# A change to a kernel

A Trainium2 kernel in raw Bass. Each change is traced through the code before it is run; then its result is given, and at the end why.

## The inputs

From the reference program:

~~~python
D_MODEL = 1024
BATCH = 1
SEQ = 256
DEPTH = 1
D_MIX = D_MODEL
D_MLSTM = D_MIX // 2
D_DIFF = D_MIX - D_MLSTM
ML_HEADS = 4
ML_HD = D_MLSTM // ML_HEADS
CONV_W = 4
CHUNK = 128
DA_HEADS = 4
DA_VD = D_DIFF // DA_HEADS
DA_QD = DA_VD // 2
Q_BLOCK = 128
REL_BUCKETS = 32
REL_MAX_DIST = 128
N_GROUPS = 4
EXP_PER_GROUP = 8
N_EXPERTS = N_GROUPS * EXP_PER_GROUP
TOP_K_FINE = 2
D_FF_EXP = 512
EPS = 1e-6
SUBLN_EPS = 1e-5
IN_COLS = 3 * D_MLSTM + 3 * D_DIFF
DEPTH_2 = 2
PLE_DIM = 256
D_FF = 2816
ROPE_THETA = 10000.0
RET_THETA = 10000.0
N_NORMS = 7
A_HEADS = 4
A_DK = 128
A_DV = 128
A_CHUNK = 64
B_Q_HEADS = 8
B_KV_HEADS = 2
B_HEAD_DIM = 64
B_WINDOW = 128
B_BLOCK = 128
C_HEADS = 4
C_DK = 256
C_DV = 512
C_CHUNK = 128
N_EVEN = (DEPTH_2 + 1) // 2
N_ODD = DEPTH_2 // 2
A_KW = A_HEADS * A_DK
A_VW = A_HEADS * A_DV
B_QW = B_Q_HEADS * B_HEAD_DIM
B_KW = B_KV_HEADS * B_HEAD_DIM
EVEN_IN = 2 * A_KW + 2 * A_VW + B_QW + 2 * B_KW
EVEN_OUT = A_VW + B_QW
C_KW = C_HEADS * C_DK
def setup_inputs(seed=0):
    out = dict(first_inputs(seed))
    for name, value in second_inputs(seed + 1).items():
        if name != "x":
            out[name + "_2"] = value
    return out
def setup_inputs(seed=0):
    import zlib
    import numpy as np
    out = dict(_drawn_inputs(seed))
    spreads = {}
    factors = {'b_rg': 3.401,
     'b_re': 3.521,
     'hgrn_lb_2': 6.872,
     'conv_b': 5.058,
     'm_norm_g': 3.312,
     'm_skip': 12.664,
     'da_norm_g': 2.976,
     'norm2_g': 2.815}
    for name, (base, spread) in spreads.items():
        noise = np.random.default_rng([zlib.crc32(name.encode()), seed]).standard_normal(out[name].shape)
        drawn = base * np.exp(spread * noise) if base else spread * noise
        out[name] = __import__('jax').numpy.asarray(drawn.astype(out[name].dtype))
    for name, factor in factors.items():
        out[name] = (out[name] * factor).astype(out[name].dtype)
    return out
~~~

## The kernel

This version passes the check below. Parts that the changes do not touch are left out, as marked.

~~~python
from contextlib import ExitStack
import numpy as np
import concourse.bass as bass
from concourse import mybir
ALU = mybir.AluOpType
ACT = mybir.ActivationFunctionType
F32 = mybir.dt.float32
F32R = mybir.dt.float32r
I32 = mybir.dt.int32
AX = mybir.AxisListType.X
P = 128
T = 256
NT = T // P
D = 1024
KC = D // P
UNIT = 2048
RING = 6
NH = 4
FF = 2816
FB = FF // 256
# ... lines 21 to 25 left out
EPS = 1e-6
# ... lines 27 to 81 left out
def two_block_kernel(nc, a, out):
    x_in = a["x"].rearrange("b (t p) d -> p (b t) d", p=P)
    out_v = out.rearrange("b (t p) d -> p (b t) d", p=P)
    scratch_dram = nc.dram_tensor("bias_rows", (NH, P, 384), F32, kind="Internal").ap()
    ctx = ExitStack()
    with ctx:
# ... lines 88 to 90 left out
        def sig(name):
            if name not in signals:
                signals[name] = ctx.enter_context(nc.semaphore(name))
            return signals[name]
        ring_at = (nc.sbuf_base + 31) // 32 * 32
        raw = sb("raw", [P, RING, UNIT])
        wl = nc.alloc_sbuf_tensor_at("wl", [P, RING, UNIT], F32R, offset=ring_at)
        wh = sb("wh", [P, RING, UNIT], F32R)
        mring = nc.alloc_sbuf_tensor_at("mring", [P, 2 * RING + 4, UNIT], F32, offset=ring_at)
        aa = sb("aa", [P, 16, 2, T], F32R)
        ah, al = aa[:, :, 0, :], aa[:, :, 1, :]
# ... lines 102 to 104 left out
        scr = sb("scr", [P, 2048])
        cA = sb("cA", [P, ALWAYS.shape[1]])
        cB = sb("cB", [P, SECOND.shape[1]])
        gb = sb("gb", [P, D])
        vrow = gb[:, 0:256]
        vcol = sb("vcol", [P, 256])
        sm = sb("sm", [P, 176])
        nrounds_i = sb("nrounds_i", [1, 8], I32)
        acc = ctx.enter_context(nc.psum_tensor("acc", [P, 4, 512], F32))
        pw = ctx.enter_context(nc.psum_tensor("pw", [P, 4, 512], F32))
        def two(ap):
            return ap.rearrange("p (c t) -> p c t", c=2)
        def cst(name):
            c0, n = COLS[name]
            if name in ALWAYS_NAMES:
                return cA[:, c0:c0 + n]
            return cB[:, c0:c0 + n]
        ident = cst("ident")
# ... lines 123 to 179 left out
        junk = arena[:, 4096:6144].rearrange("p (t d) -> p t d", t=NT)
        diag = arena[:, 6144:6400].rearrange("p (t n) -> p t n", t=NT)
        sg = arena[:, 0:2048].rearrange("p (t d) -> p t d", t=NT)
        pt = arena[:, 2048:2560].rearrange("p (t n) -> p t n", t=NT)
        pp = arena[:, 8192:10240].rearrange("p (t d) -> p t d", t=NT)
# ... lines 185 to 193 left out
        UB, n = {}, 0
# ... lines 195 to 208 left out
            def more(self, name, n=1):
                self.seen[name] = self.seen.get(name, 0) + n
                self.eng.wait_ge(sig(name), self.seen[name])
            def passed(self, name, n=1):
                self.seen[name] = self.seen.get(name, 0) + n
        @block.sync
        def _(sp):
# ... lines 216 to 293 left out
            for l in range(2):
# ... lines 295 to 299 left out
                for j in range(UB[(l, "mix_out")] - UB[(l, "mix_in")]):
                    load("b", UB[(l, "mix_in")] + j, cols_unit(w1, j * 256))
                for j in range(UB[(l, "ffn2")] - UB[(l, "mix_out")]):
                    load("b", UB[(l, "mix_out")] + j, rows_unit(w2, 2 * j if l else (2 * j + 4) % 8))
                ffn(l, 2)
# ... lines 305 to 313 stand in the diff
            def small(dst, src, name):
                pool.dma_start(dst, src, allow_slow_non_contiguous=True).then_inc(sig(name), 16)
            def gain(vec, offset):
                small(gb[:, :], bass.AP(vec.tensor, offset, [[0, P], [1, D]]), "gain_loaded")
# ... lines 318 to 377 left out
        def diff_out(w, mm, pe, h):
# ... lines 379 to 386 left out
            v0, v1 = vd[:, 0, h * P:(h + 1) * P], vd[:, 1, h * P:(h + 1) * P]
# ... lines 388 to 391 left out
        def _(pe):
# ... lines 393 to 395 left out
            def mm3(out, lh, ll, rh, rl, start, stop):
                mm(out, lh, rh, start, False)
                mm(out, lh, rl, False, False)
                return mm(out, ll, rh, False, stop)
            def unit_ready(ep, u, it=0, per=0):
                pe.wait_ge(sig(f"{ep}_lo"), per * it + (u + 1))
# ... lines 402 to 412 left out
            def pairs_of(ep, u, bank, it=0, per=0, arriving=False):
                unit_ready(ep, u, it, per)
                s = u % RING
                for m in range(2):
                    for k in range(KC):
                        if arriving and m == 0 and k != 1:
                            w.more("act_ready", 2 if k == 0 else 1)
                        c = k * 256 + m * P
                        mm(pw[:, bank + m, :], wh[:, s, c:c + P], aa[:, k, :, :].rearrange("p h t -> p (h t)"), k == 0, False)
                        last = mm(pw[:, bank + m, 0:T], wl[:, s, c:c + P], ah[:, k, :], False, k == KC - 1)
                return last
# ... lines 424 to 432 left out
            def rows(ep, u, chunk, start, stop, it=0, per=0, final=False, dst=acc, tile="first_tile"):
                unit_ready(ep, u, it, per)
                s = u % RING
                order = [(kk, t) for kk in range(2) for t in range(NT)]
                for kk, t in sorted(order, key=lambda a_: a_[1]) if final else order:
                    for half in range(2):
                        c = kk * D + half * 512
                        last = mm3(dst[:, 2 * t + half, :], ah[:, chunk + kk, t * P:(t + 1) * P],
                                   al[:, chunk + kk, t * P:(t + 1) * P], wh[:, s, c:c + 512], wl[:, s, c:c + 512],
                                   start and kk == 0, stop and kk == 1)
# ... lines 443 to 448 stand in the diff
                for c in range(KC):
                    for t in range(NT):
# ... lines 451 to 455 left out
            pe.sem_inc(sig("a_used"), RING)
            def zero(bank):
                return mm(bank.rearrange("p (a n) -> p a n", a=4), zr[:, :], zr[:, :].unsqueeze(1).broadcast_to([P, 4, P]), True, False)
# ... lines 459 to 622 left out
            def down(i):
                for j in range(2):
                    for e in range(2):
                        landed(8 + 2 * j + e, i)
                    for cc in range(2):
                        c = 2 * j + cc
                        for half in range(2):
                            for e in range(2):
                                n = 8 + 2 * j + e
                                slot = 2 * RING + n - 8 if isinstance(i, int) else M_SLOT[n]
                                wt = mring[:, slot, cc * D + half * 512:cc * D + (half + 1) * 512]
# ... lines 634 to 645 stand in the diff
                for t in range(NT):
                    pe.transpose(pw[:, 3, t * P:(t + 1) * P], sel[:, t, :, :].rearrange("p e s -> p (e s)"), ident)
# ... lines 648 to 680 left out
            with pe.Fori(0, nr * PAIRS + (PAIRS - 1)) as q:
# ... lines 682 to 696 stand in the diff
                                  x[:, t, c * P:(c + 1) * P], diag[:, t, :])
                        if t == NT - 1 and c % 2:
# ... lines 699 to 718 stand in the diff
                    for c in range(2):
# ... lines 720 to 727 stand in the diff
                w.more("x_ready")
# ... lines 729 to 742 stand in the diff
                for j in range(11):
# ... lines 744 to 752 left out
                    last.then_inc(sig("b_used"), 1)
# ... lines 754 to 809 left out
                for h in range(NH):
# ... lines 811 to 816 left out
                    v0, v1 = ia[:, 0, h * P:(h + 1) * P], ia[:, 1, h * P:(h + 1) * P]
# ... lines 818 to 822 left out
                o0 = UB[(0, "mix_out")]
                rows("b", o0, 4, True, False)
# ... lines 825 to 832 stand in the diff
                for j in range(24):
# ... lines 834 to 836 left out
                    last.then_inc(sig("b_used"), 1)
# ... lines 838 to 851 left out
                for h in range(NH):
# ... lines 853 to 858 left out
                    v0, v1 = vo[:, 0, h * 512:(h + 1) * 512], vo[:, 1, h * 512:(h + 1) * 512]
# ... lines 860 to 864 left out
                for c in range(16):
                    if c % 4 == 0:
                        w.more("heads_normed")
                    for t in range(NT):
# ... lines 869 to 871 left out
                        last = pe.transpose(pw[:, (c // 2) % 4, (c % 2) * T + t * P:(c % 2) * T + (t + 1) * P], src, ident)
# ... lines 873 to 881 stand in the diff
                    w.more("consts", 16)
# ... lines 883 to 887 left out
        def num_copy(w, act, h):
            w.more("heads_ready")
            src = pw[:, 2 + h % 2, 0:258].rearrange("p (t d) -> p t d", t=NT)
            act.activation(sm[:, 32:40].rearrange("p (t h) -> p t h", t=NT)[:, :, h:h + 1], src[:, :, P:P + 1],
                           ACT.Copy).then_inc(sig("den_copied"), 1)
# ... lines 893 to 895 left out
        def _(act):
            w = Waits(act)
            def split(ep, u, it=0, per=0):
                act.wait_ge(sig(f"{ep}_landed{u % RING}"), 16 * ((per // RING) * it + (u // RING + 1)))
                act.activation(wh[:, u % RING, :], raw[:, u % RING, :], ACT.Copy).then_inc(sig(f"{ep}_hi"), 1)
            def used(ep, u, it=0, per=0):
                act.wait_ge(sig(f"{ep}_used"), per * it + (u + 1 + RING))
            def rms(scale=1.0, bias=0.0, src=None, n=2):
                w.more("meansq_ready")
                act.activation(sm[:, 12:12 + n], sm[:, 10:10 + n] if src is None else src, ACT.Sqrt,
                               scale=scale, bias=bias).then_inc(sig("rms_ready"), 1)
# ... lines 907 to 919 left out
            def sqrt_table():
                act.activation(sm[:, 171:172], cst("tie")[:, 0:1], ACT.Sqrt)
# ... lines 922 to 989 left out
            for h in range(NH):
                w.more("exponents_ready", 2)
                for c in range(2):
                    k = 96 + 4 * (h % 2) + c
                    lo = dlog[h % 2]
                    act.activation(lo[:, c, 0:P], lo[:, c, 0:P], ACT.Exp, bias=sm[:, k:k + 1],
                                   accum_out=sm[:, k + 8:k + 9]).then_inc(sig("exponentials"), 1)
                    act.activation(lo[:, c, P:P + T], lo[:, c, P:P + T], ACT.Exp, bias=sm[:, k + 2:k + 3],
                                   accum_out=sm[:, k + 10:k + 11]).then_inc(sig("exponentials"), 1)
# ... lines 999 to 1005 left out
            for h in range(NH):
                act.activation(ah[:, 4 + h, :], pw[:, h // 2, (h % 2) * T:(h % 2 + 1) * T], ACT.Copy,
                               scale=sm[:, 93:94]).then_inc(sig("high"), 1)
# ... lines 1009 to 1029 left out
            def pair(i):
                for e in range(2):
                    act.wait_ge(sig("m_used"), i * PU + (4 * e + 4))
                    act.activation(gu, pw[:, (2, 0)[e], :], ACT.Copy).then_inc(sig("gu_ready"), 1)
                    if e == 1:
                        act.wait_ge(sig("gathered_low"), i + 2)
                        act.activation(xg_low, pw[:, 2, :], ACT.Copy).then_inc(sig("xg_ready"), 1)
# ... lines 1037 to 1040 left out
                for half in range(2):
                    act.activation(y_hi[:, half * 512:(half + 1) * 512], pw[:, 1 - half, :], ACT.Copy, scale=slot_gate).then_inc(sig("y_high"), 1)
            pair(0)
            with act.Fori(0, nr * PAIRS + (PAIRS - 1)) as q:
# ... lines 1045 to 1063 stand in the diff
                norm_in(lambda c: norm_col(l, 4 * (n - 1), c))
                def activate(par, it, b):
                    act.wait_ge(sig("ff_gate"), it * 2 + (done + b + 1))
                    g = scr[:, par * 512:(par + 1) * 512]
                    act.activation(g, g, ACT.Silu).then_inc(sig("ff_silu"), 1)
                    act.wait_ge(sig("ff_hid"), it * 2 + (done + b + 1))
# ... lines 1070 to 1134 stand in the diff
                trig(0)
                w.more("dve_result")
                act.activation(sm[:, 124:128], sm[:, 120:124], ACT.Sigmoid).then_inc(sig("act_result"), 1)
                def evac(j):
# ... lines 1139 to 1143 left out
                    elif j == 10:
                        act.activation(kb, src[:, 0:T], ACT.Copy).then_inc(sig("kb"), 1)
# ... lines 1146 to 1195 left out
            def odd():
# ... lines 1197 to 1213 left out
                o0 = UB[(1, "mix_out")]
                for j in range(4):
                    split("b", o0 + j)
                for h in range(NH):
# ... lines 1218 to 1223 left out
                    act.activation(sm[:, 144 + h:152:4], sm[:, 136 + h:144:4], ACT.Sqrt, scale=1.0 / 512,
                                   bias=eps_col(1.0)).then_inc(sig("act_result"), 1)
# ... lines 1226 to 1238 left out
        def _(dve):
            w = Waits(dve)
            def then(ins, name="dve_step", n=1):
                ins.then_inc(sig(name), 1)
                w.more(name, n)
            def split(ep, u, it=0, per=0):
                dve.wait_ge(sig(f"{ep}_hi"), per * it + (u + 1))
                dve.tensor_tensor(wl[:, u % RING, :], raw[:, u % RING, :], wh[:, u % RING, :].bitcast(F32),
                                  ALU.subtract).then_inc(sig(f"{ep}_lo"), 1)
            def mean_square(eps=EPS):
                for t in range(NT):
                    dve.tensor_tensor_reduce(scr[:, t * D:(t + 1) * D], x[:, t, :], x[:, t, :], 1.0 / D, eps,
                                             ALU.mult, ALU.add, sm[:, 10 + t:11 + t]).then_inc(sig("dve_step"), 1)
                w.more("dve_step", 2)
                dve.sem_inc(sig("meansq_ready"), 1)
# ... lines 1254 to 1319 left out
                dve.tensor_scalar(g_i, acc[0:NH, 0, 0:T], gbias[0:NH, 0:1], None, ALU.add).then_inc(sig("dve_step"), 1)
# ... lines 1321 to 1355 left out
                dve.tensor_scalar(e[:, 0:T], mrow, sm[:, 16 + h:17 + h], 0.0, ALU.subtract, ALU.max).then_inc(sig("dve_step"), 1)
# ... lines 1357 to 1369 left out
                dve.scalar_tensor_tensor(mw[h % 2], pw[:, h % 2, 0:384], P ** -0.5, e, ALU.mult, ALU.mult).then_inc(sig("dve_step"), 1)
# ... lines 1371 to 1410 left out
                dve.tensor_tensor(al[:, h, :], arena[:, F_C + h * T:F_C + (h + 1) * T], rd[:, h, :], ALU.subtract).then_inc(sig("act_ready"), 1)
# ... lines 1412 to 1419 left out
                    dve.scalar_tensor_tensor(lo[:, :, c0:c0 + n], b[:, :, c0:c0 + n], 64 ** -0.5, bias, ALU.mult, ALU.add).then_inc(sig("dve_step"), 1)
# ... lines 1421 to 1435 left out
                    dve.tensor_scalar(lo[:, 1, c0:c0 + n], lo[:, 1, c0:c0 + n], sm[:, 113 + 2 * t:114 + 2 * t], None, ALU.mult).then_inc(sig("dve_step"), 1)
# ... lines 1437 to 1464 left out
                dve.tensor_tensor(xt, xt, acc[:, 2 * t:2 * t + 2, :], ALU.add).then_inc(sig("x_new"), 1)
# ... lines 1466 to 1473 left out
            dve.sem_inc(sig("gain_free"), 1)
# ... lines 1475 to 1478 left out
                dve.tensor_tensor(lr[:, t, :], acc[:, 0, t * 36:(t + 1) * 36], br, ALU.add).then_inc(sig("dve_step"), 1)
# ... lines 1480 to 1531 left out
                dve.scalar_tensor_tensor(pos_all[:, t, 0:32], masks[:, t, :], -BIG, acc[:, 1, t * 32:(t + 1) * 32], ALU.mult, ALU.add).then_inc(sig("dve_step"), 1)
# ... lines 1533 to 1540 left out
                dve.tensor_scalar(pos_all[:, :, r * 32:(r + 1) * 32], pos_all[:, :, 0:32], -float(r * CAP), None, ALU.add).then_inc(sig("dve_step"), 1)
                dve.tensor_copy(gate_all[:, :, r * 32:(r + 1) * 32], gate_all[:, :, 0:32]).then_inc(sig("dve_step"), 1)
                dve.tensor_scalar(rt[:, 256 + r:257 + r], rt[:, 256:257], r * CAP + 0.5, None, ALU.is_gt).then_inc(sig("dve_step"), 1)
# ... lines 1544 to 1552 left out
            def pair(i):
# ... lines 1554 to 1566 left out
                for half in range(2):
                    dve.wait_ge(sig("y_high"), i * 2 + (half + 1))
                    dve.scalar_tensor_tensor(y_lo[:, half * 512:(half + 1) * 512], pw[:, 1 - half, :], slot_gate,
                                             y_hi[:, half * 512:(half + 1) * 512].bitcast(F32), ALU.mult, ALU.subtract).then_inc(sig("y_ready"), 1)
# ... lines 1571 to 1623 stand in the diff
                    dve.wait_ge(sig("b_used"), it * 6 + (u0 + (3 * b if b else 1) + RING))
                    dve.reduce_sum(two(g), pw[:, 0:2, :].rearrange("p m (h t) -> p m t h", h=2), AX).then_inc(sig("ff_gate"), 1)
                    dve.wait_ge(sig("b_used"), it * 6 + (u0 + (3 * b + 1 if b else 2) + RING))
                    dve.reduce_sum(two(hb), pw[:, 2:4, :].rearrange("p m (h t) -> p m t h", h=2), AX).then_inc(sig("ff_up"), 1)
                    dve.wait_ge(sig("ff_up"), it * 2 + (done + b + 1))
                    dve.wait_ge(sig("ff_silu"), it * 2 + (done + b + 1))
                    dve.tensor_tensor(hb, g, hb, ALU.mult).then_inc(sig("ff_hid"), 1)
# ... lines 1631 to 1665 stand in the diff
                w.more("pos", 32)
# ... lines 1667 to 1680 left out
            def even():
# ... lines 1682 to 1690 left out
                    dve.tensor_scalar(fk, fk, -1.0, 1.0, ALU.mult, ALU.add).then_inc(sig("dve_step"), 1)
# ... lines 1692 to 1701 left out
                    dve.tensor_tensor(qs, qs, eb, ALU.mult).then_inc(sig("dve_step"), 1)
                    dve.tensor_tensor(ks, ks, fk, ALU.mult).then_inc(sig("dve_step"), 1)
                    dve.tensor_tensor(kd, kd, fk, ALU.mult).then_inc(sig("dve_step"), 1)
# ... lines 1705 to 1710 left out
                    dve.tensor_tensor(far[2], kd4[:, :, 1, :], by(2), ALU.mult).then_inc(sig("dve_step"), 1)
                    dve.tensor_tensor(far[0], kd4[:, :, 0, :], by(1), ALU.mult).then_inc(sig("dve_step"), 1)
# ... lines 1713 to 1721 left out
                            dve.tensor_scalar(f, f, sm[:, 128 + h:129 + h], sm[:, 124 + h:125 + h], ALU.mult, ALU.add).then_inc(sig("dve_step"), 1)
# ... lines 1723 to 1730 left out
                _, _, cos, sin = rope[0]
# ... lines 1732 to 1737 left out
                dve.tensor_tensor(v4(tmp, 4), q_psum, over(sin, 4), ALU.mult).then_inc(sig("dve_step"), 1)
                dve.tensor_tensor(v4(qr, 4), v4(qb, 4), over(cos, 4), ALU.mult).then_inc(sig("dve_step"), 1)
                dve.tensor_tensor(v4(kr, 2), v4(acc[:, 2, :], 2), over(cos, 2), ALU.mult).then_inc(sig("dve_step"), 1)
                dve.tensor_tensor(v4(scr[:, 1024:1536], 2), v4(acc[:, 3, :], 2), over(sin, 2), ALU.mult).then_inc(sig("dve_step"), 1)
                w.more("dve_step", 4)
                dve.tensor_tensor(qr, qr, tmp, ALU.add).then_inc(sig("dve_step"), 1)
                dve.tensor_tensor(kr, kr, scr[:, 1024:1536], ALU.add).then_inc(sig("dve_step"), 1)
# ... lines 1745 to 1768 left out
                        dve.tensor_scalar(e, e, sm[:, k + 6 + t:k + 7 + t], None, ALU.mult).then_inc(sig("dve_step"), 1)
# ... lines 1770 to 1778 left out
                for h in range(NH):
# ... lines 1780 to 1783 left out
                    dve.sem_inc(sig("pairs_used"), 1)
                    dve.sem_inc(sig("weights_ready"), 1)
# ... lines 1786 to 1792 left out
                for h in range(NH):
# ... lines 1794 to 1800 stand in the diff
                dve.sem_inc(sig("pos_space"), 1)
                trig(1, cst("freq_c"))
                _, _, cos, sin = rope[1]
# ... lines 1804 to 1806 left out
                    dve.tensor_tensor(t1, x2, sin, ALU.mult).then_inc(sig("dve_step"), 1)
                    dve.tensor_tensor(t2, x1, sin, ALU.mult).then_inc(sig("dve_step"), 1)
                    w.more("dve_step", 2)
                    dve.tensor_tensor(x1, x1, cos, ALU.mult).then_inc(sig("dve_step"), 1)
                    dve.tensor_tensor(x2, x2, cos, ALU.mult).then_inc(sig("dve_step"), 1)
                    w.more("dve_step", 2)
                    dve.tensor_tensor(x1, x1, t1, ALU.subtract).then_inc(sig("dve_step"), 1)
                    dve.tensor_tensor(x2, x2, t2, ALU.add).then_inc(sig("dve_step"), 1)
# ... lines 1815 to 1822 left out
                o0 = UB[(1, "mix_out")]
# ... lines 1824 to 1830 left out
                    dve.tensor_tensor(wt[:, 0:T], pw[:, h % 2, 0:T], dec, ALU.mult).then_inc(sig("dve_step"), 1)
                    dve.tensor_tensor(wt[:, T:T + P], pw[:, h % 2, T:T + P], dec[:, 0:P], ALU.mult).then_inc(sig("dve_step"), 1)
# ... lines 1833 to 1835 left out
                def normed(h):
# ... lines 1837 to 1853 left out
                                                 ALU.mult, ALU.mult).then_inc(sig("ry"), 1)
# ... lines 1855 to 1867 stand in the diff
          "ple_w_proj_2", "ple_w_gate_2", "even_w_in_2", "even_w_out_2", "hgrn_lb_2", "hgrn_onorm_g_2", "attn_sinks_2",
# ... lines 1869 to 1883 left out
~~~

## The check

Each version is built for the chip and then run in the instruction-level simulator with its race detector on. The run must end, and the outputs must be finite and agree with the reference within bounds. A version can fail by a data race, a semaphore race, a deadlock, NaN or inf, wrong values, a read of memory that it has not written, or a refusal by the build. The simulator fills memory that was never written with NaN and refuses most reads of bytes that still belong to an earlier tile.

## Change 1, to the kernel above

~~~diff
--- before.py
+++ after.py
@@ -305,9 +305,12 @@
                 load("b", UB[(l, "ple_proj")], rows_unit(a["ple_w_proj_2"][l], 0))
                 for j in range(4):
                     load("b", UB[(l, "ple_gate")] + j, rows_unit(a["ple_w_gate_2"][l], 2 * j))
-            sp.wait_ge(sig("out_ready"), 1)
-            sp.dma_start(out_v, x[:, :, :]).then_inc(sig("out_stored"), 16)
-            sp.wait_ge(sig("out_stored"), 16)
+            for t in range(NT):
+                for half in range(2):
+                    sp.wait_ge(sig("out_ready"), 2 * t + half + 1)
+                    part = slice(half * 512, (half + 1) * 512)
+                    sp.dma_start(out_v[:, t, part], x[:, t, part]).then_inc(sig("out_stored"), 16)
+            sp.wait_ge(sig("out_stored"), 64)
         @block.gpsimd
         def _(pool):
             w = Waits(pool)
@@ -443,6 +446,24 @@
                     if final and (kk, t) == (1, 0):
                         last.then_inc(sig(tile), 1)
                 return last.then_inc(sig(f"{ep}_used"), 1)
+            def last_rows(ep, units, ready, tile="first_tile"):
+                for u, _ in units:
+                    unit_ready(ep, u)
+                for t in range(NT):
+                    for i, (u, chunk) in enumerate(units):
+                        if t == 0:
+                            ready(i)
+                        s = u % RING
+                        for kk in range(2):
+                            for half in range(2):
+                                c = kk * D + half * 512
+                                last = mm3(acc[:, 2 * t + half, :], ah[:, chunk + kk, t * P:(t + 1) * P],
+                                           al[:, chunk + kk, t * P:(t + 1) * P], wh[:, s, c:c + 512], wl[:, s, c:c + 512],
+                                           False, i == 1 and kk == 1)
+                        if t == 1:
+                            last.then_inc(sig(f"{ep}_used"), 1)
+                    if t == 0:
+                        last.then_inc(sig(tile), 1)
             def turn_tokens(src, name, xn_signals):
                 if xn_signals:
                     w.more(name, xn_signals)
@@ -634,12 +655,13 @@
                                 last = mm(pw[CAP * e:CAP * (e + 1), 1 - half, :], hid[:, e, c, :], wt, c == 0, c == 3)
                                 if cc == 1 and half == 1:
                                     last.then_inc(sig("m_used"), 1)
-            def scatter():
+            def scatter(final=False):
                 for t in range(NT):
                     for half in range(2):
                         for y in (y_hi, y_lo):
                             last = mm(acc[:, 2 * t + half, :], selT[:, t * P:(t + 1) * P], y[:, half * 512:(half + 1) * 512], False, False)
-                return last
+                    if final:
+                        last.then_inc(sig("scattered"), 1)
             def slots_turned(i):
                 pe.wait_ge(sig("gate_now"), i + 1)
                 pe.wait_ge(sig("sel_ready"), i + 1)
@@ -682,15 +704,15 @@
                 pair(q + 1)
             pairs = nr * PAIRS + PAIRS
             pe.wait_ge(sig("y_ready"), pairs * 2)
-            scatter().then_inc(sig("scattered"), 1)
+            scatter(True)
             pe.wait_ge(sig("m_used"), pairs * PU)
             pe.sem_inc(sig("b_used"), RING)
-            def keep_clock(n):
+            def keep_clock(n, bank):
                 for _ in range(n):
-                    zero(pw[:, 3, :])
-            def turn_normed(idle=19):
-                keep_clock(idle)
+                    zero(bank)
+            def turn_normed(idle=(0, 14)):
                 for t in range(NT):
+                    keep_clock(idle[t], acc[:, 0, :] if t else pw[:, 3, :])
                     w.more("diag_ready")
                     for c in range(KC):
                         last = mm(pw[:, c // 2, (c % 2) * T + t * P:(c % 2) * T + (t + 1) * P],
@@ -699,20 +721,25 @@
                             last.then_inc(sig("turned"), 1)
             def ffn(l, n, idx):
                 u0, done = UB[(l, f"ffn{n}")], idx * FB
-                turn_normed()
+                turn_normed((16, 10) if idx == 0 else (0, 14))
                 for b in range(4):
                     zero(acc[:, b, :])
                 pairs_of("b", u0, 0, arriving=True).then_inc(sig("b_used"), 1)
                 pairs_of("b", u0 + 1, 2).then_inc(sig("b_used"), 1)
-                with pe.Fori(0, 5) as it:
-                    for par in range(2):
-                        u = u0 + 2 + 3 * par
-                        pe.wait_ge(sig("ff_gate"), it * 2 + (done + par + 1))
-                        pairs_of("b", u, 0, it=it, per=6).then_inc(sig("b_used"), 1)
-                        pe.wait_ge(sig("ff_up"), it * 2 + (done + par + 1))
-                        pairs_of("b", u + 1, 2, it=it, per=6).then_inc(sig("b_used"), 1)
+                def step(it, par, last=False):
+                    u = u0 + 2 + 3 * par
+                    pe.wait_ge(sig("ff_gate"), it * 2 + (done + par + 1))
+                    pairs_of("b", u, 0, it=it, per=6).then_inc(sig("b_used"), 1)
+                    pe.wait_ge(sig("ff_up"), it * 2 + (done + par + 1))
+                    pairs_of("b", u + 1, 2, it=it, per=6).then_inc(sig("b_used"), 1)
+                    if not last:
                         pe.wait_ge(sig("ff_ready"), it * 2 + (done + par + 1))
                         rows("b", u + 2, 8 + 2 * par, False, False, it=it, per=6)
+                with pe.Fori(0, 4) as it:
+                    for par in range(2):
+                        step(it, par)
+                step(4, 0)
+                step(4, 1, last=True)
                 if n == 2:
                     w.more("p_loaded", 16)
                     pe.wait_ge(sig("ff_gate"), done + FB)
@@ -720,8 +747,7 @@
                         for t in range(NT):
                             last = pe.transpose(pw[:, 0, c * T + t * P:c * T + (t + 1) * P], pt[:, t, c * P:(c + 1) * P], ident)
                     last.then_inc(sig("p_turned"), 1)
-                pe.wait_ge(sig("ff_ready"), done + FB)
-                rows("b", u0 + 32, 8, False, True, final=True)
+                last_rows("b", ((u0 + 31, 10), (u0 + 32, 8)), lambda i: pe.wait_ge(sig("ff_ready"), done + FB - 1 + i))
             def ple(l):
                 w.more("act_ready")
                 rows("b", UB[(l, "ple_proj")], 12, True, True, final=True, dst=pw, tile="proj_tile")
@@ -729,14 +755,18 @@
                 for c in range(KC):
                     if c % 4 == 0:
                         w.more("pp_ready")
+                    if c == 6:
+                        w.more("pp_late")
                     for t in range(NT):
                         last = pe.transpose(pw[:, c // 2, (c % 2) * T + t * P:(c % 2) * T + (t + 1) * P],
                                             x[:, t, c * P:(c + 1) * P], ident)
                     if c % 2:
                         last.then_inc(sig("turned"), 1)
-                for j in range(4):
+                g0 = UB[(l, "ple_gate")]
+                for j in range(2):
                     w.more("act_ready", 2)
-                    rows("b", UB[(l, "ple_gate")] + j, 2 * j, j == 0, j == 3, final=j == 3)
+                    rows("b", g0 + j, 2 * j, j == 0, False)
+                last_rows("b", ((g0 + 2, 4), (g0 + 3, 6)), lambda i: w.more("act_ready", 2))
             def even():
                 u0 = UB[(0, "mix_in")]
                 turn_normed()
@@ -825,8 +855,7 @@
                 rows("b", o0 + 1, 6, False, False)
                 turn_heads(oh, pw[:, 0:2, :])
                 w.more("act_ready", 4)
-                rows("b", o0 + 2, 0, False, False)
-                rows("b", o0 + 3, 2, False, True, final=True)
+                last_rows("b", ((o0 + 2, 0), (o0 + 3, 2)), lambda i: None)
             def odd():
                 u0 = UB[(1, "mix_in")]
                 turn_normed()
@@ -873,9 +902,11 @@
                     if c % 2:
                         last.then_inc(sig("ro_turned"), 1)
                 w.passed("ry", 8)
-                for j in range(8):
+                o0 = UB[(1, "mix_out")]
+                for j in range(6):
                     w.more("act_ready")
-                    rows("b", UB[(1, "mix_out")] + j, 2 * j, j == 0, j == 7, final=j == 7)
+                    rows("b", o0 + j, 2 * j, j == 0, False)
+                last_rows("b", ((o0 + 6, 12), (o0 + 7, 14)), lambda i: w.more("act_ready"))
             for l in range(2):
                 ffn(l, 1, 2 * l)
                 if l == 0:
@@ -1045,19 +1076,29 @@
                 pair(q + 1)
             act.wait_ge(sig("m_used"), nr * (PAIRS * PU) + PAIRS * PU)
             split("b", 0)
+            def eps_col(factor):
+                return sm[:, 169:170] if factor == 4.0 else sm[:, 168:169]
+            def sum_root(t, factor=1.0):
+                w.more("sum_ready")
+                act.activation(sm[:, 12 + t:13 + t], sm[:, 10 + t:11 + t], ACT.Sqrt, scale=factor / D,
+                               bias=eps_col(factor)).then_inc(sig("rms_ready"), 1)
+            def square_x(t):
+                for half in range(2):
+                    w.more("x_new")
+                    part = slice(half * 512, (half + 1) * 512)
+                    act.activation(junk[:, t, part], x[:, t, part], ACT.Square,
+                                   accum_out=sm[:, 152 + 2 * t + half:153 + 2 * t + half]).then_inc(sig("squares"), 1)
+                sum_root(t)
+            sqrt_table()
+            for t in range(NT):
+                square_x(t)
+            for t in range(NT):
+                square_x(t)
             split("b", 1)
-            rms()
             def ahead(u, n):
                 for j in range(n):
                     split("b", u + j)
             def norm_in(col):
-                sqrt_table()
-                for t in range(NT):
-                    w.more("x_new")
-                    act.activation(junk[:, t, :], x[:, t, :], ACT.Square, accum_out=sm[:, 10 + t:11 + t]).then_inc(sig("act_step"), 1)
-                    w.more("act_step")
-                    act.activation(sm[:, 12 + t:13 + t], sm[:, 10 + t:11 + t], ACT.Sqrt, scale=1.0 / D,
-                                   bias=eps_col(1.0)).then_inc(sig("rms_ready"), 1)
                 highs(col, KC)
             def ffn(l, n, idx):
                 u0, done = UB[(l, f"ffn{n}")], idx * FB
@@ -1070,65 +1111,75 @@
                     act.activation(ah[:, 8 + 2 * par:10 + 2 * par, :],
                                    two(scr[:, 1024 + par * 512:1536 + par * 512]), ACT.Copy).then_inc(sig("ff_high"), 1)
                 silu_table()
-                with act.Fori(0, 5) as it:
+                def step(it, par):
+                    u = u0 + 2 + 3 * par
+                    split("b", u, it, 6)
+                    split("b", u + 1, it, 6)
+                    activate(par, it, par)
+                    split("b", u + 2, it, 6)
+                with act.Fori(0, 4) as it:
                     for par in range(2):
-                        u = u0 + 2 + 3 * par
-                        split("b", u, it, 6)
-                        split("b", u + 1, it, 6)
-                        activate(par, it, par)
-                        split("b", u + 2, it, 6)
+                        step(it, par)
+                for par in range(2):
+                    step(4, par)
                 split("b", u0 + 32)
+                ahead(u0 + 33, 2)
                 activate(0, 0, FB - 1)
                 if n == 2:
                     w.more("p_turned")
                     act.activation(ah[:, 12:14, :], two(pw[:, 0, :]), ACT.Copy).then_inc(sig("high"), 1)
-                ahead(u0 + 33, 3)
-                residual_rms(u0 + 32, 4.0)
-            def residual_rms(u, factor):
+                ahead(u0 + 35, 1)
+                residual_rms(u0 + 32, 4.0, n == 1)
+            def residual_rms(u, factor, normed=True):
                 sqrt_table()
                 for t in range(NT):
-                    if u is None:
+                    if t == 0:
+                        w.more("first_tile")
+                    else:
+                        used("b", u)
+                    for half in range(2):
+                        if half == 1:
+                            w.more("gained")
+                        act.activation(junk[:, t, half * 512:(half + 1) * 512], acc[:, 2 * t + half, :], ACT.Square,
+                                       accum_out=sm[:, 152 + 2 * t + half:153 + 2 * t + half]).then_inc(sig("squares"), 1)
+                    sum_root(t, factor)
+                    if normed:
+                        square_x(t)
+            def gated_rms(u, normed):
+                for t in range(NT):
+                    act.activation(sm[:, 171:172], cst("tie")[:, 0:1], ACT.Sigmoid)
+                    if t == 0:
+                        w.more("first_tile")
+                    else:
+                        used("b", u)
+                    for half in range(2):
+                        act.activation(sg[:, t, half * 512:(half + 1) * 512], acc[:, 2 * t + half, :], ACT.Sigmoid).then_inc(sig("ple_gate"), 1)
+                    sqrt_table()
+                    for half in range(2):
                         w.more("ple_y")
-                        src = sg[:, t, :].rearrange("p (b n) -> p b n", b=2)
-                    else:
-                        src = acc[:, 2 * t:2 * t + 2, :]
-                        if t == 0:
-                            w.more("first_tile")
-                        else:
-                            used("b", u)
-                    act.activation(junk[:, t, :].rearrange("p (b n) -> p b n", b=2), src,
-                                   ACT.Square, accum_out=sm[:, 10 + t:11 + t]).then_inc(sig("squares"), 1)
-                    w.more("squares")
-                    act.activation(sm[:, 12 + t:13 + t], sm[:, 10 + t:11 + t], ACT.Sqrt, scale=factor / D,
-                                   bias=eps_col(factor)).then_inc(sig("rms_ready"), 1)
-            def eps_col(factor):
-                return sm[:, 169:170] if factor == 4.0 else sm[:, 168:169]
+                        act.activation(junk[:, t, half * 512:(half + 1) * 512], sg[:, t, half * 512:(half + 1) * 512], ACT.Square,
+                                       accum_out=sm[:, 152 + 2 * t + half:153 + 2 * t + half]).then_inc(sig("squares"), 1)
+                    sum_root(t)
+                    if normed:
+                        square_x(t)
             def trig(l):
                 w.more("dve_result")
                 _, _, cos, sin = rope[l]
                 act.activation(sin, trig_in[l], ACT.Sin).then_inc(sig("act_result"), 1)
                 act.activation(cos, trig_in[l], ACT.Sin, scale=0.5).then_inc(sig("act_result"), 1)
             def ple(l):
-                w.passed("x_new", 2)
+                w.passed("x_new", 4)
                 v0 = UB[(l, "ple_proj")]
-                for t in range(NT):
-                    if t == 0:
-                        w.more("proj_tile")
-                    else:
-                        used("b", v0)
-                    act.activation(pp[:, t, :].rearrange("p (b n) -> p b n", b=2), pw[:, 2 * t:2 * t + 2, :], ACT.Copy).then_inc(sig("pp_ready"), 1)
+                w.more("proj_tile")
+                act.activation(pp[:, 0, :].rearrange("p (b n) -> p b n", b=2), pw[:, 0:2, :], ACT.Copy).then_inc(sig("pp_ready"), 1)
+                used("b", v0)
+                act.activation(pp[:, 1, 0:512], pw[:, 2, :], ACT.Copy).then_inc(sig("pp_ready"), 1)
                 highs(None, KC)
                 split("b", v0 + 3)
                 split("b", v0 + 4)
                 if l == 0:
                     ahead(v0 + 5, 2)
-                for t in range(NT):
-                    if t == 0:
-                        w.more("first_tile")
-                    else:
-                        used("b", v0 + 4)
-                    act.activation(sg[:, t, :].rearrange("p (b n) -> p b n", b=2), acc[:, 2 * t:2 * t + 2, :], ACT.Sigmoid).then_inc(sig("ple_gate"), 1)
-                residual_rms(None, 1.0)
+                gated_rms(v0 + 4, l == 0)
             def even():
                 u0 = UB[(0, "mix_in")]
                 norm_in(lambda c: norm_col(0, 2, c))
@@ -1571,53 +1622,100 @@
             pair(0)
             with dve.Fori(0, nr * PAIRS + (PAIRS - 1)) as q:
                 pair(q + 1)
-            dve.wait_ge(sig("scattered"), 1)
+            def halves(t):
+                return [(h, x[:, t, h * 512:(h + 1) * 512]) for h in range(2)]
+            def sum_halves(t):
+                w.more("squares", 2)
+                dve.tensor_tensor(sm[:, 10 + t:11 + t], sm[:, 152 + 2 * t:153 + 2 * t], sm[:, 153 + 2 * t:154 + 2 * t],
+                                  ALU.add).then_inc(sig("sum_ready"), 1)
+            def rstd(t):
+                w.more("rms_ready")
+                then(dve.reciprocal(sm[:, 14 + t:15 + t], sm[:, 12 + t:13 + t]))
+            def diagonal(t):
+                sum_halves(t)
+                rstd(t)
+                dve.tensor_scalar(diag[:, t, :], ident, sm[:, 14 + t:15 + t], None, ALU.mult).then_inc(sig("diag_ready"), 1)
+            w.passed("x_new", 2)
             for t in range(NT):
-                dve.tensor_tensor(x[:, t, :].rearrange("p (b n) -> p b n", b=2), x[:, t, :].rearrange("p (b n) -> p b n", b=2),
-                                  acc[:, 2 * t:2 * t + 2, :], ALU.add).then_inc(sig("dve_step"), 1)
-            w.more("dve_step", 2)
-            mean_square()
-            w.more("rms_ready")
-            then(dve.reciprocal(sm[:, 14:16], sm[:, 12:14]))
+                dve.wait_ge(sig("scattered"), t + 1)
+                for h, xh in halves(t):
+                    dve.tensor_tensor(xh, xh, acc[:, 2 * t + h, :], ALU.add).then_inc(sig("x_new"), 1)
+            w.more("x_new", 4)
             w.more("gain_loaded", 16)
             for t in range(NT):
-                dve.scalar_tensor_tensor(x[:, t, :], x[:, t, :], sm[:, 14 + t:15 + t], gb[:, :], ALU.mult, ALU.mult).then_inc(sig("x_new"), 1)
-            w.more("x_new", 2)
+                sum_halves(t)
+                rstd(t)
+                for h, xh in halves(t):
+                    dve.scalar_tensor_tensor(xh, xh, sm[:, 14 + t:15 + t], gb[:, h * 512:(h + 1) * 512], ALU.mult, ALU.mult).then_inc(sig("x_new"), 1)
+            w.more("x_new", 4)
             dve.sem_inc(sig("gain_free"), 1)
+            for t in range(NT):
+                diagonal(t)
             split("b", 0)
-            split("b", 1)
             w.more("consts", 32)
             def ahead(u, n):
                 for j in range(n):
                     split("b", u + j)
             def norm_in(col, late=None):
-                for t in range(NT):
-                    w.more("rms_ready")
-                    then(dve.reciprocal(sm[:, 14 + t:15 + t], sm[:, 12 + t:13 + t]))
-                    dve.tensor_scalar(diag[:, t, :], ident, sm[:, 14 + t:15 + t], None, ALU.mult).then_inc(sig("diag_ready"), 1)
                 if late is not None:
                     split("b", late)
                 lows(col, KC)
-            def add_normed(src, u, product=None):
+            def normed_half(t, h):
+                dve.scalar_tensor_tensor(x[:, t, h * 512:(h + 1) * 512], scr[:, t * D + h * 512:t * D + (h + 1) * 512],
+                                         sm[:, 14 + t:15 + t], x[:, t, h * 512:(h + 1) * 512],
+                                         ALU.mult, ALU.add).then_inc(sig("x_new"), 1)
+            def add_normed(u, normed=True):
                 w.more("gain_loaded", 16)
-                g2 = gb[:, :].rearrange("p (b n) -> p b n", b=2)
                 for t in range(NT):
-                    if u is None:
-                        product(t)
+                    if t == 0:
+                        w.more("first_tile")
+                    else:
+                        dve.wait_ge(sig("b_used"), u + 1 + RING)
+                    dve.tensor_tensor(scr[:, t * D + 512:(t + 1) * D], acc[:, 2 * t + 1, :], gb[:, 512:D], ALU.mult).then_inc(sig("gained"), 1)
                     w.more("squares")
-                    then(dve.tensor_tensor(scr[:, t * D:(t + 1) * D].rearrange("p (b n) -> p b n", b=2), src(t), g2, ALU.mult))
+                    dve.tensor_tensor(scr[:, t * D:t * D + 512], acc[:, 2 * t, :], gb[:, 0:512], ALU.mult).then_inc(sig("dve_step"), 1)
+                    w.more("gained")
+                    w.more("dve_step")
                     if t == 1:
                         dve.sem_inc(sig("gain_free"), 1)
-                    w.more("rms_ready")
-                    then(dve.reciprocal(sm[:, 14 + t:15 + t], sm[:, 12 + t:13 + t]))
-                    dve.scalar_tensor_tensor(x[:, t, :], scr[:, t * D:(t + 1) * D], sm[:, 14 + t:15 + t], x[:, t, :],
-                                             ALU.mult, ALU.add).then_inc(sig("x_new"), 1)
-                w.more("x_new", 2)
-            def in_psum(t):
-                return acc[:, 2 * t:2 * t + 2, :]
+                    w.more("squares")
+                    dve.tensor_tensor(sm[:, 10 + t:11 + t], sm[:, 152 + 2 * t:153 + 2 * t], sm[:, 153 + 2 * t:154 + 2 * t],
+                                      ALU.add).then_inc(sig("sum_ready"), 1)
+                    rstd(t)
+                    for h in range(2):
+                        normed_half(t, h)
+                    w.more("x_new", 2)
+                    if normed:
+                        diagonal(t)
+            def add_gated(normed):
+                w.more("gain_loaded", 16)
+                for t in range(NT):
+                    for h in range(2):
+                        part = slice(h * 512, (h + 1) * 512)
+                        w.more("ple_gate")
+                        dve.tensor_tensor(sg[:, t, part], sg[:, t, part], pp[:, t, part], ALU.mult).then_inc(sig("ple_y"), 1)
+                    w.more("ple_y", 2)
+                    for h in range(2):
+                        part = slice(h * 512, (h + 1) * 512)
+                        dve.tensor_tensor(scr[:, t * D + h * 512:t * D + (h + 1) * 512], sg[:, t, part], gb[:, part], ALU.mult).then_inc(sig("dve_step"), 1)
+                    w.more("dve_step", 2)
+                    if t == 1:
+                        dve.sem_inc(sig("gain_free"), 1)
+                    sum_halves(t)
+                    rstd(t)
+                    for h in range(2):
+                        normed_half(t, h)
+                        if not normed:
+                            w.more("x_new")
+                            dve.sem_inc(sig("out_ready"), 1)
+                    if normed:
+                        w.more("x_new", 2)
+                        diagonal(t)
             def ffn(l, n, idx):
                 u0, done = UB[(l, f"ffn{n}")], idx * FB
                 norm_in(lambda c: norm_col(l, 4 * (n - 1), c), u0 + 1 if l == 1 and n == 1 else None)
+                if l == 0 and n == 1:
+                    split("b", u0 + 1)
                 def activate(par, it, b):
                     hb = scr[:, 1024 + par * 512:1536 + par * 512]
                     g = scr[:, par * 512:(par + 1) * 512]
@@ -1631,35 +1729,38 @@
                     dve.wait_ge(sig("ff_high"), it * 2 + (done + b + 1))
                     dve.tensor_tensor(al[:, 8 + 2 * par:10 + 2 * par, :], two(hb),
                                       rd[:, 8 + 2 * par:10 + 2 * par, :], ALU.subtract).then_inc(sig("ff_ready"), 1)
-                with dve.Fori(0, 5) as it:
+                def step(it, par):
+                    u = u0 + 2 + 3 * par
+                    split("b", u, it, 6)
+                    split("b", u + 1, it, 6)
+                    activate(par, it, par)
+                    split("b", u + 2, it, 6)
+                with dve.Fori(0, 4) as it:
                     for par in range(2):
-                        u = u0 + 2 + 3 * par
-                        split("b", u, it, 6)
-                        split("b", u + 1, it, 6)
-                        activate(par, it, par)
-                        split("b", u + 2, it, 6)
+                        step(it, par)
+                for par in range(2):
+                    step(4, par)
                 split("b", u0 + 32)
+                ahead(u0 + 33, 2)
                 activate(0, 0, FB - 1)
                 if n == 2:
                     w.more("high")
                     dve.tensor_tensor(al[:, 12:14, :], two(pw[:, 0, :]),
                                       rd[:, 12:14, :], ALU.subtract).then_inc(sig("act_ready"), 1)
-                ahead(u0 + 33, 2)
-                add_normed(in_psum, u0 + 32)
+                add_normed(u0 + 32, n == 1)
             def ple(l):
                 v0 = UB[(l, "ple_proj")]
                 dve.sem_inc(sig("x_ready"), 1)
+                dve.wait_ge(sig("b_used"), v0 + 1 + RING)
+                dve.tensor_copy(pp[:, 1, 512:D], pw[:, 3, :]).then_inc(sig("pp_late"), 1)
+                w.more("pp_late")
                 split("b", v0 + 2)
                 lows(None, KC)
                 split("b", v0 + 3)
                 split("b", v0 + 4)
                 if l == 0:
                     ahead(v0 + 5, 1)
-                def product(t):
-                    w.more("ple_gate")
-                    then(dve.tensor_tensor(sg[:, t, :], sg[:, t, :], pp[:, t, :], ALU.mult))
-                    dve.sem_inc(sig("ple_y"), 1)
-                add_normed(lambda t: sg[:, t, :].rearrange("p (b n) -> p b n", b=2), None, product)
+                add_gated(l == 0)
             def trig(l, freq):
                 pos, k, cos, sin = rope[l]
                 ang = trig_in[l]
@@ -1794,7 +1895,7 @@
                     w.more("high")
                     dve.tensor_tensor(al[:, h, :], ga[:, h * T:(h + 1) * T], rd[:, h, :], ALU.subtract).then_inc(sig("act_ready"), 1)
                 ahead(UB[(0, "ffn2")], 2)
-                add_normed(in_psum, UB[(0, "mix_out")] + 3)
+                add_normed(UB[(0, "mix_out")] + 3)
             def odd():
                 u0 = UB[(1, "mix_in")]
                 norm_in(lambda c: norm_col(1, 2, c), u0 + 2)
@@ -1855,13 +1956,12 @@
                 for j in range(4, 8):
                     split("b", o0 + j)
                 ahead(UB[(1, "ffn2")], 2)
-                add_normed(in_psum, o0 + 7)
+                add_normed(o0 + 7)
             for l in range(2):
                 ffn(l, 1, 2 * l)
                 (even, odd)[l]()
                 ffn(l, 2, 2 * l + 1)
                 ple(l)
-            dve.sem_inc(sig("out_ready"), 1)
 INPUTS = ["x", "w_in", "conv_w", "conv_b", "w_mq", "w_mk", "w_mgate", "b_mgate", "m_norm_g", "m_skip", "lambda_qk",
           "da_norm_g", "rel_bias", "w_out", "norm1_g", "norm2_g", "w_rg", "b_rg", "w_re", "b_re", "w_eg", "w_eu", "w_ed",
           "normf_g", "p_2", "positions_2", "norm_g_2", "ffn1_w_in_2", "ffn1_w_out_2", "ffn2_w_in_2", "ffn2_w_out_2",
~~~

### Trace

1. Diff in order.
- sp: one store of `x` becomes four, on `out_ready` 1..4 and `out_stored` 64.
- pe: new `last_rows` (acc banks 0-3, `first_tile`, `b_used`); `scatter` increments `scattered` per tile; `turn_normed` idles on pw bank 3 or acc bank 0; the ffn loop is peeled; ple waits `pp_late`; ple, even and odd end in `last_rows`.
- act: `square_x`, `sum_root`, halved `residual_rms`, `gated_rms`; sm 152..155; `squares`, `sum_ready`, `gained`.
- dve: halved adds, `diagonal`, `add_normed` on `first_tile` and `gained`, `add_gated`, `pp_late`.

2. Output. With `l == 1`, `add_gated(False)` runs `w.more("x_new")` then `dve.sem_inc(sig("out_ready"), 1)` in order (t,h) = (0,0),(0,1),(1,0),(1,1). sp waits 1,2,3,4 for those same slices, and the last wait is 4 × 16 = 64. Each half is complete before its store. Closed.

3. Peeled ffn loop. it 0..3 covers units u0+2..u0+25; `step(4,0)` uses u0+26, 27, 28; `step(4,1)` uses u0+29, 30 and leaves u0+31 to `last_rows`. Can `ahead(u0+33, 2)` before the last `activate` stall? Units u0+33 and u0+34 share slots with u0+27 and u0+28, which PE uses in `step(4,0)` without the last activation. u0+35 shares with u0+29 and comes later. al chunk 8 is rewritten by the last activation after `b_used` shows u0+29 used, hence after u0+28's rows. No cycle.

4. `last_rows` accumulation. Tile 0 takes both units into banks 0, 1, then tile 1 into banks 2, 3. The `ready(i)` waits come at t = 0, i = 0 and 1: ff_ready done+10, then done+11. `b_used` is incremented per unit at t = 1, so two in all; `used("b", u0+32)` covers both. `first_tile` is incremented once per call, at t = 0.

5. MoE tail. `scattered` reaches 1 after banks 0, 1 and 2 after banks 2, 3. dve adds four halves, giving four `x_new`; act's `square_x` takes them one each. dve waits four, then does sum, root, scale per tile, giving four more; act's second pair of `square_x` takes those. Rewriting sm 152 is held back by `sum_root`'s `sum_ready`. `w.passed("x_new", 2)` matches the two block-one increments if the left-out dve lines do not count them; those lines are left out, as are the addresses of y_hi and selT relative to `junk` and the writer of sm 168.

6. `x_new` later. act's `w.passed("x_new", 4)` in ple stands for ffn2's four halves, since `residual_rms(..., n == 1)` skips `square_x` there. For l = 0 `gated_rms` takes four after ple. dve waits 2 per tile. Counts agree.

7. Idle matmuls. In `turn_normed`, t = 1 zeroes acc bank 0 after diag_ready for tile 0. `diagonal(0)` follows `w.more("dve_step")` and both `squares`, so bank 0 and bank 1 have been read by both engines. Closed by `diagonal` coming after `w.more("x_new", 2)`.

8. Bank sharing in `add_normed`. act squares bank 2t first while dve multiplies bank 2t+1 (`gained`). act then waits `gained` before bank 2t+1, and dve waits `squares` before bank 2t. The Trainium skill's PSUM page says two engines on one bank and quadrant collide, reads included; this hand-over keeps act and dve apart. It holds only if dve's first read comes after PE finishes the tile.

9. So what is dve's gate for t = 0? `w.more("first_tile")`, a running count inside dve's own `Waits`. Is every increment counted there? The printed second-block increments come one per `last_rows`: ffn1 (l = 0) 1, even 2, ffn2 3, ple gate 4 (`last_rows("b", ((g0 + 2, 4), (g0 + 3, 6)), ...)` with the default tile), ffn1 (l = 1) 5, odd 6, ffn2 7, ple 8. ple's projection uses `proj_tile` and adds none.

10. dve's counts, relative to the same base: ffn1 waits 1, even 2, ffn2 3. ple on dve goes `x_ready`, `b_used`, `pp_late`, splits, `lows`, `add_gated`. `add_gated` waits gain_loaded, ple_gate, ple_y, dve_step, squares, rms_ready, x_new; there is neither `w.more("first_tile")` nor `w.passed("first_tile")`. act does count it, in `gated_rms`. So in l = 1 ffn1 dve waits for 4, which ple's gate already met. An uncounted block-one increment would only make the lag larger.

11. Does another wait cover it? For l = 1, n = 1, dve runs the last `activate`, whose `ff_ready` increment releases PE's `ready(1)`. It then enters `add_normed`: gain_loaded concerns a load freed by `gain_free` back in ple's `add_gated`. Next is the stale first_tile wait, then `dve.tensor_tensor(scr[:, t * D + 512:(t + 1) * D], acc[:, 2 * t + 1, :], gb[:, 512:D], ALU.mult)`. The `squares` wait that would trail act's correct gate comes after this read. Nothing printed orders it after PE.

12. PE at that time has just passed ff_ready done+11, with unit u0+32's tile 0 still to run: for kk 0, 1 and half 0, 1, three matmuls each, half 1 writing acc bank 1. dve reads bank 1 while PE writes it, and even a late write would leave the product unordered. The same lag returns in odd, where dve waits 5, met by ffn1, and in the second layer's ffn2, where it waits 6.

13. Forecast: layer 0 has matching counts. The first fault is layer 1's ffn1, where dve's read of acc bank 1 has no order with PE's accumulating writes, a PSUM race and bank conflict. The stale wait does not hang, and wrong numbers would only follow from the race. The left-out items of step 5 are possible, while this one follows from printed lines.

Verdict before the run: it fails with a data race (chance of passing: 5 in 100).

### Result

The version deadlocked.

~~~text
DeadlockException: Deadlock detected!
simulate(): machine quiescent with 52 timeline(s) still parked — deadlock:
  core 0 I-2105: parked on SemWait { wait: SyncWait { sync_type: semaphore, id: 197, ant_name: Some("diag_ready"), wait_mode: sem_ge_imm, wait_value: Some(1), wait_reg: None }, receive_overhead_ns: 29 }
  core 0 I-401: parked on SemWait { wait: SyncWait { sync_type: semaphore, id: 130, ant_name: Some("b_used"), wait_mode: sem_ge_reg, wait_value: None, wait_reg: Some("SP_tmp_398") }, receive_overhead_ns: 0 }
  core 0 I-7252: parked on SemWait { wait: SyncWait { sync_type: semaphore, id: 235, ant_name: Some("sum_ready"), wait_mode: sem_ge_imm, wait_value: Some(1), wait_reg: None }, receive_overhead_ns: 8 }
[cut]
~~~

## Trying a fix

Two printed lines are parked at value 1: `sum_ready`, which only `sum_root` in act awaits, and `diag_ready`, which PE awaits in `turn_normed`. PE is thus past `scatter(True)`, and act has very likely issued both `squares` of tile 0. The dve line is cut. Before its first `sum_ready`, dve must pass `w.more("x_new", 4)`. Six increments exist by then: two from block one, four from the halved adds. Step 5 left open whether dve counts the first two; likely a left-out `w.more` does, so the added `w.passed("x_new", 2)` raises the wait to 2 + 2 + 4 = 8. The count must hold each increment once, so the added line goes. The opposite slip, found in steps 10 to 12, is mended too: `add_gated` must count the gate's `first_tile`.

~~~diff
--- before.py
+++ after.py
@@ -1636,5 +1636,4 @@
                 rstd(t)
                 dve.tensor_scalar(diag[:, t, :], ident, sm[:, 14 + t:15 + t], None, ALU.mult).then_inc(sig("diag_ready"), 1)
-            w.passed("x_new", 2)
             for t in range(NT):
                 dve.wait_ge(sig("scattered"), t + 1)
@@ -1689,4 +1688,5 @@
                         diagonal(t)
             def add_gated(normed):
+                w.passed("first_tile")
                 w.more("gain_loaded", 16)
                 for t in range(NT):
~~~

With block one counted once, dve waits for 6, reaches `sum_halves(0)`, and releases act and then PE. In layer 1 `add_normed` then waits for the fifth, sixth and seventh second-block `first_tile` instead of the fourth to sixth, and each is incremented before it is needed. The risk is in left-out lines: whether dve counted block one's `x_new` and `first_tile`, and whether columns 152 to 155 and 168 of `sm` are free and written in time. Chance of passing: 62 in 100.

The patched version failed with a data race.

~~~text
RaceCondition: Single-core race (core 0)
WRITE(sm) without proper synchronization with prior op WRITE(sm) which is Activation instruction #497, but this WRITE is only synchronized with Activation instructions through #494.
Prior Instruction I-7680 : ACT Activation out=[dt.float32@sm_set+171:[[176, 128], [1, 1]]] in=[dt.float32@cA_set+768:[[780, 128], [1, 1]], 0, 1, 0] func=ActivationFunctionType.Sigmoid 
Current Instruction I-7684 : ACT Activation out=[dt.float32@sm_set+171:[[176, 128], [1, 1]]] in=[dt.float32@cA_set+768:[[780, 128], [1, 1]], 0, 1, 0] func=ActivationFunctionType.Sqrt 
~~~

### A second try, on top of the first

The run shows that the deadlock is gone; a fault it hid now shows. Both instructions named are act's own one-column writes of `sm` column 171, in `gated_rms`: I-7680 is the `ACT.Sigmoid` table load at the top of the tile loop, I-7684 the Sqrt of `sqrt_table()`. Between them stand only the `first_tile` or `used` wait and two sigmoids into `sg`. The wait was met by PE's work, which had waited for nothing from Activation #497 or later, so it proves nothing about #497; the message puts the knowledge at #494. Change 1 brought both writes into one tile with no wait on act's own work. The repair must await something ordered after the Sigmoid load: the tile's two `ple_gate` increments, on later act instructions. From tile 0 to tile 1, `squares` and then `sum_ready` in `sum_root` already give that order.

~~~diff
--- before.py
+++ after.py
@@ -1155,4 +1155,5 @@
                     for half in range(2):
                         act.activation(sg[:, t, half * 512:(half + 1) * 512], acc[:, 2 * t + half, :], ACT.Sigmoid).then_inc(sig("ple_gate"), 1)
+                    w.more("ple_gate", 2)
                     sqrt_table()
                     for half in range(2):
~~~

Per tile act adds two to `ple_gate` and now waits for those two, giving 2, 4, 6, 8 over both layers. Its own earlier instructions raise the count, so the wait cannot hang, and the next tile's increments come after it. dve's counts stay as they were. What remains is a later hidden fault: layer 1 and the four stores may not have run yet, and unprinted uses of `sm` or the arena could still race. Chance of passing: 77 in 100.

The patched version passed the check.

The pass bears out the lower `x_new` count and the added order on column 171; the patched version was not run on a chip. The patch removes the deadlock and the reported race. No printed line reads column 171, so as far as the printed code shows the added wait changes no value: it only gives the check the order that it asks for. It also orders the Sqrt after both of the tile's sigmoids, which is more than the message asked. "The repair must await something" is too strong: giving the `ACT.Sigmoid` load its own free `sm` column would do. dve's counts in left-out lines were guessed; no run tested the `first_tile` hunk alone.

## Why change 1 failed

`passed` raises dve's private count without waiting, so it fits only increments not yet counted; `more` waits for an absolute total. Both rules come from the code. Before the change no `passed` stood ahead of `w.more("x_new", 2)`. A chip would hang too: by the printed code no other engine supplies the missing two. Second rule, from the race message: for the check, two writes of one place by act need an explicit drain between them or a wait on something ordered after the first, since issue order alone does not satisfy it.

The trace in hindsight. Step 5 met the line and left it conditional: "matches the two block-one increments if the left-out dve lines do not count them". Step 6 then called the later counts in agreement without settling that base.

The removed lines point to it. The earlier kernel made two `x_new` increments, then ran `w.more("x_new", 2)` and `dve.sem_inc(sig("gain_free"), 1)`, with no `passed`. Had block one been uncounted, that wait would have been met by the older two increments and would have guarded nothing. The run without the added line got past this point.

Step 5's "dve waits four, then does sum, root, scale per tile" is therefore false, since in the failing version that wait never ends, and so is step 6's "Counts agree" for dve. Step 13's "layer 0 has matching counts" and its placing of the first fault in layer 1's ffn1 are false too: the run stops before layer 0's first `turn_normed` can finish.

Steps 9 to 12 describe a further fault, the missing `first_tile` count in `add_gated`. No run showed its race: the failing version stopped earlier, and both patched versions hold `w.passed("first_tile")` there. Step 1 lists `gated_rms`, but no step compares its two writes of `sm` column 171, the race that the first try uncovered.

To carry over. When a change adds `passed` to a running semaphore count, add up that engine's earlier waits and the increments that can precede its next wait. The waits of the old passing code show whether the earlier increments were already counted. Check scratch outputs as well: for two writes of one place by act, or two by dve, the check asks for a wait or an explicit drain between them that covers the first write. A wait met by another engine's unrelated work does not do; for act and dve, two writes to separate places need none.
